# A change to a kernel

A Trainium2 kernel in Tile. Each change is traced through the code before it is run; then its result is given, and at the end why.

## The inputs

From the reference program:

~~~python
D_MODEL = 1024
BATCH = 1
SEQ = 128
DEPTH = 1
DEC_BATCH = 1
DEC_SEQ = 512
PAST_LEN = 128
GRID_W = 64
H_A = 8
DK = 64
DV = 64
W_A = H_A * DV
W_B = 512
CONV_W = 3
CHUNK = 64
D_FF = ((8 * D_MODEL // 3 + 255) // 256) * 256
N_IN = 3 * H_A * DK + W_A + 2 * H_A + 2 * H_A + 3 * W_B + 2 * D_MODEL
SPLITS = tuple(np.cumsum([3 * H_A * DK, W_A, 2 * H_A, 2 * H_A, 3 * W_B]).tolist())
EPS = 1e-6
kernel_name = "hybrid_deltanet_shortconv_diffusion_step"
_drawn_inputs = setup_inputs
def setup_inputs(seed: int = 0) -> dict:
    key = jax.random.key(seed)
    ks = jax.random.split(key, 20)
    nrm = lambda k, shape, s: jax.random.normal(k, shape, jnp.float32) * s
    dt = jnp.exp(jax.random.uniform(ks[10], (DEPTH, 2, H_A), jnp.float32,
                                    np.log(1e-3), np.log(1e-1)))
    return {
        "x_prompt": nrm(ks[0], (BATCH, SEQ, D_MODEL), 1.0),
        "x_sample": nrm(ks[1], (DEC_BATCH, DEC_SEQ, D_MODEL), 1.0),
        "state_delta": nrm(ks[2], (DEC_BATCH, DEPTH, 2, H_A, DK, DV), 0.05),
        "c": nrm(ks[3], (DEC_BATCH, D_MODEL), 1.0),
        "c_ctx": nrm(ks[4], (D_MODEL,), 1.0),
        "w_mod": nrm(ks[5], (DEPTH, D_MODEL, 6 * D_MODEL), 0.5 * D_MODEL ** -0.5),
        "b_mod": nrm(ks[6], (DEPTH, 6 * D_MODEL), 0.02),
        "norm_gains": 1.0 + nrm(ks[7], (DEPTH, 4, D_MODEL), 0.02),
        "w_in": nrm(ks[8], (DEPTH, D_MODEL, N_IN), D_MODEL ** -0.5),
        "conv_qkv": nrm(ks[9], (DEPTH, CONV_W, 3 * H_A * DK), CONV_W ** -0.5),
        "a_log": jnp.log(jax.random.uniform(ks[11], (DEPTH, 2, H_A), jnp.float32, 1.0, 16.0)),
        "dt_bias": dt + jnp.log(-jnp.expm1(-dt)),
        "onorm": 1.0 + nrm(ks[12], (DEPTH, DV), 0.02),
        "conv_sc": nrm(ks[13], (DEPTH, CONV_W, W_B), CONV_W ** -0.5),
        "w_branch_a": nrm(ks[14], (DEPTH, W_A, D_MODEL), W_A ** -0.5),
        "w_branch_b": nrm(ks[15], (DEPTH, W_B, D_MODEL), W_B ** -0.5),
        "w_out": nrm(ks[16], (DEPTH, D_MODEL, D_MODEL), D_MODEL ** -0.5),
        "w_ffn_in": nrm(ks[17], (DEPTH, D_MODEL, 2 * D_FF), D_MODEL ** -0.5),
        "w_ffn_out": nrm(ks[18], (DEPTH, D_FF, D_MODEL), D_FF ** -0.5),
    }
def setup_inputs(seed=0):
    import zlib
    import numpy as np
    out = dict(_drawn_inputs(seed))
    spreads = {}
    factors = {'state_delta': 8.0, 'onorm': 8.0}
    for name, (base, spread) in spreads.items():
        noise = np.random.default_rng([zlib.crc32(name.encode()), seed]).standard_normal(out[name].shape)
        drawn = base * np.exp(spread * noise) if base else spread * noise
        out[name] = __import__('jax').numpy.asarray(drawn.astype(out[name].dtype))
    for name, factor in factors.items():
        out[name] = (out[name] * factor).astype(out[name].dtype)
    return out
~~~

## The kernel

This version passes the check below. Parts that the changes do not touch are left out, as marked.

~~~python
# ... lines 1 to 4 stand in the diff
import concourse.tile as tile
from concourse import mybir
F32 = mybir.dt.float32
F32R = mybir.dt.float32r
I32 = mybir.dt.int32
AF = mybir.ActivationFunctionType
ALU = mybir.AluOpType
AX = mybir.AxisListType
PSUM = bass.MemoryType.PSUM
DRAM = bass.MemoryType.DRAM
P = 128
D = 1024
KT = D // P
CTX = 128
LAT = 512
TOK = CTX + LAT
NT = TOK // P
HALF = TOK // 2
# ... lines 23 to 26 left out
DFF = 2816
FT = DFF // P
EPS = 1e-6
NEG = -1.0e30
NIN_T = 45
class Kernel:
    def __init__(self, ctx, tc, ins, outs, dbg=None):
        self.tc, self.nc, self.ctx = tc, tc.nc, ctx
        self.I, self.O = ins, outs
        self.dbg = dbg or (lambda name, ap: None)
    def split(self, raw, shape, tag, pool=None, bufs=None):
        nc = self.nc
        pool = pool or self.wpool
        kw = {} if bufs is None else {"bufs": bufs}
        hi = pool.tile(shape, F32R, name=tag + "h", tag=tag + "h", **kw)
        lo = pool.tile(shape, F32R, name=tag + "l", tag=tag + "l", **kw)
        n = shape[1] // 2
        for s in (slice(0, n), slice(n, 2 * n)):
            nc.scalar.copy(out=hi[:, s], in_=raw[:, s])
# ... lines 46 to 52 stand in the diff
        nc = self.nc
        xh = pool.tile([P, n], F32, name=tag + "xh", tag=tag + "xh")
        t = pool.tile([P, n], F32, name=tag + "t", tag=tag + "t")
        nc.vector.tensor_scalar(out=xh, in0=x, scalar1=-0.5, scalar2=None, op0=ALU.mult)
        nc.vector.tensor_scalar(out=out.bitcast(I32), in0=x.bitcast(I32), scalar1=-0.5,
                                scalar2=1597463007.0, op0=ALU.mult, op1=ALU.add)
        for _ in range(3):
            nc.vector.tensor_tensor(out=t, in0=out, in1=out, op=ALU.mult)
            nc.vector.tensor_tensor(out=t, in0=t, in1=xh, op=ALU.mult)
            nc.vector.scalar_tensor_tensor(out=out, in0=t, scalar=1.5, in1=out,
                                           op0=ALU.add, op1=ALU.mult)
    def mm3(self, out, ah, al, bh, bl, start, stop):
        mm = self.nc.tensor.matmul
        mm(out, lhsT=ah, rhs=bh, start=start, stop=False)
        mm(out, lhsT=ah, rhs=bl, start=False, stop=False)
        mm(out, lhsT=al, rhs=bh, start=False, stop=stop)
    def gemm_cm(self, w, xT, half, kt=KT):
        ps = self.psd.tile([P, 512], F32, name="d", tag="d")[:, 0:HALF]
        sl = slice(half * HALF, (half + 1) * HALF)
        for k in range(kt):
            self.mm3(ps, w[0][:, k, :], w[1][:, k, :], xT[0][:, k, sl], xT[1][:, k, sl],
                     k == 0, k == kt - 1)
        return ps
    def constants(self):
# ... lines 77 to 81 left out
        ident = c.tile([P, P], F32, name="ident")
        nc.gpsimd.affine_select(out=ident, in_=ones, pattern=[[-1, P]], compare_op=ALU.is_equal,
                                fill=0.0, base=0, channel_multiplier=1)
        self.ident = ident
# ... lines 86 to 111 left out
    def cond(self):
        nc = self.nc
        cv = self.cst.tile([P, KT, 2], F32, name="cv")
        nc.sync.dma_start(out=cv, in_=self.I["c2"])
        th = self.cst.tile([P, KT, 2], F32, name="cth")
        nc.scalar.activation(out=th, in_=cv, func=AF.Tanh, scale=0.5)
        nc.vector.tensor_scalar(out=th, in0=th, scalar1=0.5, scalar2=0.5, op0=ALU.mult, op1=ALU.add)
        nc.vector.tensor_tensor(out=cv, in0=cv, in1=th, op=ALU.mult)
        cs = self.cst.tile([P, KT, 4], F32R, name="cs")
# ... lines 121 to 162 stand in the diff
                                            in1=self.gains[:, gain, :].unsqueeze(2).broadcast_to([P, KT, 2]),
                                            op0=ALU.add, op1=ALU.mult)
        return s
    def rstd(self, xs, pool, tag, eps=EPS, scale=1.0 / D):
        nc = self.nc
        acc = pool.tile([P, len(xs)], F32, name=tag + "acc", tag=tag + "acc", bufs=2)
        for i, x in enumerate(xs):
            junk = pool.tile([P, x.shape[-1]], F32, name=tag + "junk", tag=tag + "junk", bufs=1)
            nc.scalar.activation(out=junk, in_=x, func=AF.Square, accum_out=acc[:, i:i + 1])
        v = pool.tile([P, 1], F32, name=tag + "v", tag=tag + "v", bufs=2)
        if len(xs) == 2:
            nc.vector.tensor_tensor(out=v, in0=acc[:, 0:1], in1=acc[:, 1:2], op=ALU.add)
            nc.vector.tensor_scalar(out=v, in0=v, scalar1=scale, scalar2=eps, op0=ALU.mult, op1=ALU.add)
        else:
            nc.vector.tensor_scalar(out=v, in0=acc, scalar1=scale, scalar2=eps, op0=ALU.mult, op1=ALU.add)
# ... lines 178 to 202 stand in the diff
        pw = self.psw.tile([P, 1024], F32, name="w", tag="w")
        for t in range(NT):
            nc.tensor.transpose(pw[:, t * P:(t + 1) * P], rows[:, t * P:(t + 1) * P], self.ident)
        par = c.tile([P, 2, 16], F32, name="par")
# ... lines 207 to 213 stand in the diff
                                in1=pv[:, :, 0:16], op=ALU.add)
        nc.vector.tensor_scalar(out=x[:, :, 16:32], in0=pv[:, :, 16:32], scalar1=-1.0, scalar2=None, op0=ALU.mult)
        nc.vector.scalar_tensor_tensor(out=u, in0=x, scalar=-1.0, in1=x, op0=ALU.mult, op1=ALU.max)
        nc.scalar.activation(out=u, in_=u, func=AF.Exp, scale=-1.0)
        nc.vector.tensor_scalar(out=w1, in0=u, scalar1=1.0, scalar2=None, op0=ALU.add)
# ... lines 219 to 232 left out
        pg = self.psw.tile([P, 1024], F32, name="w", tag="w")
# ... lines 234 to 257 left out
        egl = c.tile([P, 2, NT, H], F32, name="egl")
        for c2 in range(2):
# ... lines 260 to 266 stand in the diff
            nc.tensor.matmul(pr[32:40, s], lhsT=g[:, 1, t, :], rhs=self.tri[:, 1, :], start=True, stop=True)
            nc.tensor.matmul(pr[64:72, s], lhsT=g[:, 1, t, :], rhs=self.tri[:, 1, :], start=True, stop=False)
            nc.tensor.matmul(pr[64:72, s], lhsT=lnb[:, 1, t, :], rhs=self.ident, start=False, stop=True)
        scr = self.dram.tile([3, 2, H, NT, 64], F32, name="scr")
# ... lines 271 to 279 left out
    def conv(self, src, taps, i, y, off, nrow, ctx):
# ... lines 281 to 288 left out
        if ctx:
            nc.vector.scalar_tensor_tensor(out=y[:, 64:65], in0=src[:, 63:64], scalar=taps[:, 0, i:i + 1],
                                           in1=y[:, 64:65], op0=ALU.mult, op1=ALU.add)
            nc.vector.scalar_tensor_tensor(out=y[:, 63:64], in0=src[:, 64:65], scalar=taps[:, 2, i:i + 1],
                                           in1=y[:, 63:64], op0=ALU.mult, op1=ALU.add)
    def qkv(self, p, hT):
        nc = self.nc
        out = []
# ... lines 297 to 303 stand in the diff
                nc.scalar.activation(out=y[:, o:o + HALF], in_=ps, func=AF.Copy, scale=self.taps[:, 1, i:i + 1])
                self.conv(ps, self.taps, i, y, o, 5, h == 0)
            th = self.ab.tile([P, TOK], F32, name="th", tag="dt", bufs=2)
            nc.scalar.activation(out=th, in_=y, func=AF.Tanh, scale=0.5)
            nc.vector.scalar_tensor_tensor(out=y, in0=th, scalar=1.0, in1=y, op0=ALU.add, op1=ALU.mult)
# ... lines 309 to 315 stand in the diff
        T5 = lambda a: a.rearrange("p (t h x) -> p t h x", t=NT, h=2)
# ... lines 317 to 326 left out
        for j in range(2):
            sq = dn.tile([P, TOK], F32, name="sq", tag="t25")
# ... lines 329 to 338 left out
        for n_, (a, r) in enumerate((("eGB", rk), ("eT", rk), ("eG", rq))):
            for d in range(2):
                nc.vector.tensor_tensor(out=fac[:, n_, d], in0=g[a][:, d, :, h2], in1=r, op=ALU.mult)
        for d in range(2):
            nc.vector.tensor_scalar(out=fac[:, 3, d], in0=g["beta"][:, d, :, h2], scalar1=0.5, scalar2=None, op0=ALU.mult)
        qh = dn.tile([P, TOK], F32, name="qh", tag="t25")
# ... lines 345 to 353 stand in the diff
            nc.vector.tensor_tensor(out=qt[:, :, :, d, :], in0=T5(q), in1=bc(fac[:, 2, d], 64), op=ALU.mult)
            nc.vector.tensor_tensor(out=kl[:, d], in0=T5(k), in1=bc(fac[:, 1, d], 64), op=ALU.mult)
            nc.vector.tensor_tensor(out=bv[:, d], in0=T5(v), in1=bc(fac[:, 3, d], 64), op=ALU.mult)
        kqT = dn.tile([P, 2, TOK], F32, name="kqT", tag="kb")
        for j, x in enumerate((kh, qh)):
            pw = self.psw.tile([P, 1024], F32, name="w", tag="w")
# ... lines 360 to 373 stand in the diff
                                  in_=g["scr"][i, c2, h2].rearrange("h t x -> (h t x)").unsqueeze(0).broadcast_to([64, TOK]))
        pc = lambda a, d: bc(g[a][:, d, :, h2].rearrange("p t h -> p h t"), 64)
        sub = lambda o, a, b: nc.vector.tensor_tensor(out=o, in0=a, in1=b, op=ALU.subtract)
# ... lines 377 to 410 left out
        Md, E = self.Md, self.E
# ... lines 412 to 417 left out
        B = dn.tile([P, 32, 32], F32, name="blk", tag="kb")
        X = dn.tile([P, 32, 32], F32, name="X", tag="qx")
        tmp = dn.tile([P, 256], F32, name="otmp")
# ... lines 421 to 438 left out
        for c2 in range(2):
            s0 = slice(c2 * 64, c2 * 64 + 32)
            s1 = slice(c2 * 64 + 32, c2 * 64 + 64)
# ... lines 442 to 447 left out
        for c2 in range(2):
            s0 = slice(c2 * 64, c2 * 64 + 32)
            s1 = slice(c2 * 64 + 32, c2 * 64 + 64)
# ... lines 451 to 455 left out
            nc.scalar.activation(out=Ev[s0, 0, :, 32:64], in_=pw[s0, 0:320].rearrange("p (m x) -> p m x", x=32),
                                 func=AF.Copy, scale=-1.0)
            nc.vector.tensor_scalar(out=Ev[s1, 1, :, 0:32], in0=pw[s1, 0:320].rearrange("p (m x) -> p m x", x=32),
                                    scalar1=-1.0, scalar2=None, op0=ALU.mult)
# ... lines 460 to 466 stand in the diff
        bc = lambda a, n: a.unsqueeze(len(a.shape)).broadcast_to(list(a.shape) + [n])
        wT = dn.tile([P, 2, NT, 2, 64], F32, name="wT")
        for c2 in range(2):
            s = slice(c2 * 64, c2 * 64 + 64)
# ... lines 471 to 480 left out
        for part in range(2):
# ... lines 482 to 495 left out
        st = self.I["state"]
# ... lines 497 to 500 left out
        for s_ in range(8):
            ns = 2 if s_ < 2 else 1
            hf = s_ % 2
            ps = self.pss.tile([P, 512], F32, name="s", tag="s")
# ... lines 505 to 519 left out
            xs = [x for x in range(ns) if not (x == 0 and s_ == 7)]
# ... lines 521 to 549 left out
        sq = dn.tile([P, TOK], F32, name="sq", tag="o25")
# ... lines 551 to 564 left out
    def zgate(self, p, hT):
        nc = self.nc
        w = self.load_w(self.I["w_in"][13 + p], [P, KT, P])
        for h in range(2):
            s = slice(h * HALF, (h + 1) * HALF)
            ps = self.gemm_cm(w, hT, h)
            th = self.ab.tile([P, HALF], F32, name="zt", tag="dt", bufs=2)
            nc.scalar.activation(out=th, in_=ps, func=AF.Tanh, scale=0.5)
            nc.vector.scalar_tensor_tensor(out=self.zf[:, p, s], in0=th, scalar=1.0, in1=ps, op0=ALU.add, op1=ALU.mult)
    def short(self, i, hT):
        nc = self.nc
        ab = self.ab
        wc = self.load_w(self.I["w_in"][17 + 3 * i], [P, KT, P])
        cx = ab.tile([P, TOK], F32, name="cx", tag="dt", bufs=2)
        y = ab.tile([P, TOK], F32, name="cy", tag="dt", bufs=2)
        for h in range(2):
            ps = self.gemm_cm(wc, hT, h)
            nc.scalar.copy(out=cx[:, h * HALF:(h + 1) * HALF], in_=ps)
        wx = self.load_w(self.I["w_in"][18 + 3 * i], [P, KT, P])
        for h in range(2):
            s = slice(h * HALF, (h + 1) * HALF)
            ps = self.gemm_cm(wx, hT, h)
            nc.vector.tensor_tensor(out=cx[:, s], in0=cx[:, s], in1=ps, op=ALU.mult)
        nc.scalar.activation(out=y, in_=cx, func=AF.Copy, scale=self.tapsc[:, 1, i:i + 1])
        self.conv(cx, self.tapsc, i, y, 0, 10, True)
        wb = self.load_w(self.I["w_in"][19 + 3 * i], [P, KT, P])
        for h in range(2):
            s = slice(h * HALF, (h + 1) * HALF)
# ... lines 593 to 655 stand in the diff
                x = self.qkv(p, hT)
                with first():
                    pre[p] = self.prepare(p, x)
# ... lines 659 to 673 stand in the diff
            self.zgate(3, hT)
# ... lines 675 to 786 stand in the diff
    r["x_prompt"] = f("x_prompt").reshape(CTX, D)
    r["x_sample"] = f("x_sample").reshape(LAT, D)
    r["state"] = f("state_delta").reshape(2, H, DK, DK)
    c2 = np.stack([f("c_ctx").reshape(D), f("c").reshape(D)], axis=-1)
# ... lines 791 to 799 left out
    tiles = [ba]
# ... lines 801 to 808 left out
    r["w_in"] = np.stack([tl(t) for t in tiles])
    r["conv_qkv"] = f("conv_qkv").reshape(3, 12, P).transpose(2, 0, 1)
    r["conv_sc"] = f("conv_sc").reshape(3, 4, P).transpose(2, 0, 1)
    r["a_log"] = f("a_log").reshape(1, 16)
    r["dt_bias"] = f("dt_bias").reshape(1, 16)
    on = f("onorm").reshape(DK)
# ... lines 815 to 827 stand in the diff
    r["sel"] = sel
    return {k: np.ascontiguousarray(v) for k, v in r.items()}
_OUTS = {"y_prompt": (CTX, D), "y_sample": (LAT, D), "state": (2, H, DK, DK)}
def build(nc, arrays, dbg=None):
    ins = {n: nc.dram_tensor(f"in_{n}_dram", a.shape, mybir.dt.from_np(a.dtype), kind="ExternalInput").ap()
           for n, a in arrays.items()}
    outs = {n: nc.dram_tensor(f"out_{n}_dram", s, F32, kind="ExternalOutput").ap() for n, s in _OUTS.items()}
# ... lines 835 to 845 left out
~~~

## The check

Each version is built for the chip and then run in the instruction-level simulator with its race detector on. The run must end, and the outputs must be finite and agree with the reference within bounds. A version can fail by a data race, a semaphore race, a deadlock, NaN or inf, wrong values, a read of memory that it has not written, or a refusal by the build. The simulator fills memory that was never written with NaN and refuses most reads of bytes that still belong to an earlier tile. Tile gives a tile its slot at its first write; tiles of one tag take their slots in the order in which the code first writes them, while other ready work may be reordered; a deadlock over slots is found when the kernel is built.

## Change 1, to the kernel above

~~~diff
--- before.py
+++ after.py
@@ -1,4 +1,4 @@
-import math
+import itertools
 from contextlib import ExitStack
 import numpy as np
 import concourse.bass as bass
@@ -46,7 +46,7 @@
             nc.vector.tensor_tensor(out=lo[:, s], in0=raw[:, s], in1=hi[:, s].bitcast(F32), op=ALU.subtract)
         return hi, lo
     def load_w(self, src, shape):
-        raw = self.wpool.tile(shape, F32, name="wr", tag="wr")
+        raw = self.wpool.tile(shape, F32, name="wr", tag="wr", bufs=2)
         self.nc.sync.dma_start(out=raw, in_=src)
         return self.split(raw, shape, "w")
     def rsqrt(self, out, x, pool, n, tag):
@@ -121,42 +121,41 @@
         nc.scalar.copy(out=cs[:, :, 0:2], in_=cv)
         nc.vector.tensor_tensor(out=cs[:, :, 2:4], in0=cv, in1=cs[:, :, 0:2].bitcast(F32), op=ALU.subtract)
         self.cs = cs
-    def mod_rows(self, blk):
-        nc = self.nc
-        ps = [self.psd.tile([P, 512], F32, name="d", tag="d") for _ in range(2)]
+    def mod_job(self, blk, alloc, finish, load=None):
+        nc = self.nc
+        ps = [alloc(), alloc()]
         for k in range(KT):
-            w = self.load_w(self.I["w_mod"][blk, k], [P, D])
+            w = (load or self.load_w)(self.I["w_mod"][blk, k], [P, D])
             for h in range(2):
                 for i in range(2):
                     nc.tensor.matmul(ps[h][0:4, :], lhsT=self.cs[:, k, :], rhs=w[i][:, h * 512:(h + 1) * 512],
                                      start=(k == 0 and i == 0), stop=(k == KT - 1 and i == 1))
+            if k < KT - 1:
+                yield
         for h in range(2):
-            row = self.cst.tile([5, 512], F32, name="mrow", tag="mrow", bufs=1)
+            row = self.cst.tile([5, 512], F32, name="mrow", tag="mrow", bufs=2)
             nc.sync.dma_start(out=row[4:5, :], in_=self.I["b_mod"][blk, :, h * 512:(h + 1) * 512])
             nc.scalar.copy(out=row[0:4, :], in_=ps[h][0:4, :])
-            yield h, row
-    def mod_cm(self, blk, name):
-        nc = self.nc
-        out = self.cst.tile([P, KT, 2], F32, name=name)
-        for h, row in self.mod_rows(blk):
+            finish(h, row)
+        yield
+    def cm_finish(self, out):
+        nc = self.nc
+        def f(h, row):
             ps = self.psd.tile([P, 512], F32, name="d", tag="d")
             for k in range(4):
                 nc.tensor.matmul(ps[:, 2 * k:2 * k + 2], lhsT=row[:, k * P:(k + 1) * P], rhs=self.selb[:, :, 0],
                                  start=True, stop=True)
             nc.scalar.copy(out=out[:, 4 * h:4 * h + 4, :], in_=ps[:, 0:8].rearrange("p (k v) -> p k v", v=2))
-        return out
-    def mod_tm(self, blk, gain, name):
-        nc = self.nc
-        out = self.gtp.tile([P, 2, D], F32, name=name, tag="gt")
-        g = self.gtp.tile([P, D], F32, name="grow", tag="grow")
-        nc.sync.dma_start(out=g, in_=self.I["gains_row"][gain:gain + 1].broadcast_to([P, D]))
-        for h, row in self.mod_rows(blk):
+        return f
+    def tm_finish(self, out, g):
+        nc = self.nc
+        def f(h, row):
             s = slice(h * 512, (h + 1) * 512)
             for v in range(2):
                 ps = self.psd.tile([P, 512], F32, name="d", tag="d")
                 nc.tensor.matmul(ps, lhsT=self.selb[:, v, :], rhs=row, start=True, stop=True)
                 nc.vector.tensor_tensor(out=out[:, v, s], in0=g[:, s], in1=ps, op=ALU.mult)
-        return out
+        return f
     def scale_of(self, sc, gain, name):
         s = self.cst.tile([P, KT, 2], F32, name=name)
         self.nc.vector.scalar_tensor_tensor(out=s, in0=sc, scalar=1.0,
@@ -178,25 +177,11 @@
         r = pool.tile([P, 1], F32, name=tag + "r", tag=tag + "r", bufs=2)
         self.rsqrt(r, v, pool, 1, tag)
         return r
-    def norm_T(self, xn, scale, shift, hT, alloc, tmp):
-        nc = self.nc
-        for k in range(KT):
-            f = tmp.tile([P, TOK], F32, name="hf", tag="hf", bufs=2)
-            for v, tiles in ((0, range(0, 1)), (1, range(1, NT))):
-                ps = alloc()
-                n = len(tiles) * P
-                for i, t in enumerate(tiles):
-                    nc.tensor.transpose(ps[:, i * P:(i + 1) * P], xn[t][:, k * P:(k + 1) * P], self.ident)
-                o = 0 if v == 0 else CTX
-                nc.scalar.activation(out=f[:, o:o + n], in_=ps[:, 0:n], func=AF.Identity,
-                                     scale=scale[:, k, v:v + 1], bias=shift[:, k, v:v + 1])
-            nc.vector.tensor_copy(out=hT[0][:, k, :], in_=f)
-            nc.vector.tensor_tensor(out=hT[1][:, k, :], in0=f, in1=hT[0][:, k, :].bitcast(F32), op=ALU.subtract)
     def gates(self, hT):
         nc = self.nc
         c = self.gat
         w = self.load_w(self.I["w_in"][0], [P, KT, P])
-        rows = self.dn.tile([P, TOK], F32, name="barows", tag="t25")
+        rows = self.da.tile([P, TOK], F32, name="barows", tag="t25")
         for h in range(2):
             ps = self.gemm_cm(w, hT, h)
             nc.scalar.copy(out=rows[:, h * HALF:(h + 1) * HALF], in_=ps)
@@ -207,7 +192,7 @@
         nc.sync.dma_start(out=par[:, 0, :], in_=self.I["dt_bias"].broadcast_to([P, 16]))
         nc.sync.dma_start(out=par[:, 1, :], in_=self.I["a_log"].broadcast_to([P, 16]))
         nc.scalar.activation(out=par[:, 1, :], in_=par[:, 1, :], func=AF.Exp)
-        gtmp = self.dn.tile([P, 4, NT, 32], F32, name="gtmp", tag="t25")
+        gtmp = self.da.tile([P, 4, NT, 32], F32, name="gtmp", tag="t25")
         x, u, w1, l = (gtmp[:, i] for i in range(4))
         pv = pw[:, 0:TOK].rearrange("p (t x) -> p t x", x=P)
         nc.vector.tensor_tensor(out=x[:, :, 0:16], in0=par[:, 0, :].unsqueeze(1).broadcast_to([P, NT, 16]),
@@ -260,7 +245,7 @@
             nc.scalar.activation(out=egl[:, c2].rearrange("p t h -> p (t h)"), in_=pl[:, c2 * 512:c2 * 512 + n],
                                  func=AF.Exp)
         pr = self.psw.tile([P, 1024], F32, name="w", tag="w")
-        rsb = self.dn.tile([P, TOK], F32, name="rsb", tag="t25")
+        rsb = self.da.tile([P, TOK], F32, name="rsb", tag="t25")
         for t in range(NT):
             s = slice(t * P, (t + 1) * P)
             nc.tensor.matmul(pr[0:8, s], lhsT=g[:, 0, t, :], rhs=self.tri[:, 0, :], start=True, stop=True)
@@ -297,7 +282,7 @@
         for j in range(3):
             w = self.load_w(self.I["w_in"][1 + 3 * p + j], [P, KT, P])
             i = 4 * j + p
-            y = self.ab.tile([P, TOK], F32, name="cm", tag="cm", bufs=4)
+            y = self.da.tile([P, TOK], F32, name="cm", tag="cm", bufs=4)
             for h in range(2):
                 ps = self.gemm_cm(w, hT, h)
                 o = h * HALF
@@ -309,7 +294,7 @@
             out.append(y)
         return out
     def prepare(self, p, qkv):
-        nc, dn, g = self.nc, self.dn, self.g
+        nc, dn, dc, g = self.nc, self.da, self.dc, self.g
         mm = nc.tensor.matmul
         h2 = slice(2 * p, 2 * p + 2)
         bc = lambda a, n: a.unsqueeze(len(a.shape)).broadcast_to(list(a.shape) + [n])
@@ -345,9 +330,9 @@
         kh = dn.tile([P, TOK], F32, name="kh", tag="t25")
         nc.vector.tensor_tensor(out=T5(kh), in0=T5(k), in1=bc(rk, 64), op=ALU.mult)
         nc.vector.tensor_tensor(out=T5(qh), in0=T5(q), in1=bc(rq, 64), op=ALU.mult)
-        kt = dn.tile([P, 2, NT, 2, 64], F32, name="kt")
-        kl = dn.tile([P, 2, NT, 2, 64], F32, name="kl", bufs=2)
-        bv = dn.tile([P, 2, NT, 2, 64], F32, name="bv")
+        kt = dc.tile([P, 2, NT, 2, 64], F32, name="kt")
+        kl = dc.tile([P, 2, NT, 2, 64], F32, name="kl", bufs=2)
+        bv = dc.tile([P, 2, NT, 2, 64], F32, name="bv")
         qt = dn.tile([P, NT, 2, 2, 64], F32, name="qt", tag="qx")
         for d in range(2):
             nc.vector.tensor_tensor(out=kt[:, d], in0=T5(k), in1=bc(fac[:, 0, d], 64), op=ALU.mult)
@@ -360,14 +345,14 @@
             for t in range(NT):
                 nc.tensor.transpose(pw[:, t * P:(t + 1) * P], x[:, t * P:(t + 1) * P], self.ident)
             nc.scalar.copy(out=kqT[:, j, :], in_=pw[:, 0:TOK])
-        qtT = dn.tile([P, 2, NT, P], F32, name="qtT", bufs=2)
+        qtT = dc.tile([P, 2, NT, P], F32, name="qtT", bufs=2)
         for hd in range(2):
             pw = self.psw.tile([P, 1024], F32, name="w", tag="w")
             for t in range(NT):
                 nc.tensor.transpose(pw[:, t * P:(t + 1) * P], qt[:, t, hd].rearrange("p d x -> p (d x)"), self.ident)
             nc.scalar.copy(out=qtT[:, hd].rearrange("p t x -> p (t x)"), in_=pw[:, 0:TOK])
         em = dn.tile([P, 2, 2, NT, 64], F32, name="em")
-        ea = dn.tile([P, 2, 2, NT, 64], F32, name="ea", bufs=2)
+        ea = dc.tile([P, 2, 2, NT, 64], F32, name="ea", bufs=2)
         for c2 in range(2):
             for t_, d, i in ((em, 0, 0), (em, 1, 2), (ea, 0, 0), (ea, 1, 1)):
                 nc.sync.dma_start(out=t_[c2 * 64:c2 * 64 + 64, d].rearrange("p h t x -> p (h t x)"),
@@ -460,7 +445,7 @@
         self.dbg(f"E{p}", E)
         return dict(kt=kt, kl=kl, bv=bv, qtT=qtT, ea=ea)
     def scan(self, p, pre):
-        nc, dn, g, E = self.nc, self.dn, self.g, self.E
+        nc, dn, g, E = self.nc, self.dc, self.g, self.E
         kt, kl, bv, qtT, ea = (pre[n] for n in ("kt", "kl", "bv", "qtT", "ea"))
         mm = nc.tensor.matmul
         h2 = slice(2 * p, 2 * p + 2)
@@ -593,63 +578,89 @@
             ps = self.gemm_cm(wb, hT, h)
             nc.vector.tensor_tensor(out=y[:, s], in0=y[:, s], in1=ps, op=ALU.mult)
         nc.sync.dma_start(out=self.ybd[i], in_=y)
+    def gate_th(self, i, hT):
+        nc = self.nc
+        w = self.load_w(self.I["w_in"][29 + i], [P, KT, P])
+        t = self.ab.tile([P, TOK], F32, name="gt", tag="dt", bufs=2)
+        for h in range(2):
+            ps = self.gemm_cm(w, hT, h)
+            nc.scalar.activation(out=t[:, h * HALF:(h + 1) * HALF], in_=ps, func=AF.Tanh, scale=0.5)
+        nc.sync.dma_start(out=self.thd[i], in_=t)
     def run(self):
-        nc, tc, ctx, I, O = self.nc, self.tc, self.ctx, self.I, self.O
+        nc, tc, I, O = self.nc, self.tc, self.I, self.O
         pool = lambda st, name, bufs=1, **kw: st.enter_context(
             tc.tile_pool(name=name, bufs=bufs, **({} if kw.get("space") == DRAM else {"reuse_waits": "tile"}), **kw))
+        stack = lambda *a, **kw: (lambda st: (st, pool(st, *a, **kw)))(ExitStack())
+        ctx = self.ctx
         self.cst = pool(ctx, "cst")
-        self.wpool = pool(ctx, "wp", 2)
         self.dram = pool(ctx, "dram", 1, space=DRAM)
         self.psd = pool(ctx, "psd", 3, space=PSUM)
-        hst = ExitStack()
-        hp = pool(hst, "hp", side="right")
-        newhT = lambda: [hp.tile([P, KT, TOK], F32R, name=f"hT{i}", tag=f"hT{i}") for i in range(2)]
-        hT = newhT()
-        self.constants()
-        self.cond()
-        xrow = lambda t: I["x_prompt"] if t == 0 else I["x_sample"][(t - 1) * P:t * P]
-        x1d = self.dram.tile([NT, P, D], F32, name="x1d")
-        mid = ExitStack()
-        self.ab = pool(mid, "ab", side="right")
+        wst, self.wpool = stack("wp", 2)
+        abst, self.ab = stack("ab", side="right")
+        hst, hp = stack("hp", side="right")
+        hT = [hp.tile([P, KT, TOK], F32R, name=f"hT{i}") for i in range(2)]
         self.zf = self.ab.tile([P, 4, TOK], F32, name="zf")
         self.ybd = self.dram.tile([4, P, TOK], F32, name="ybd")
+        self.thd = self.dram.tile([16, P, TOK], F32, name="thd")
+        x1d = self.dram.tile([NT, P, D], F32, name="x1d")
+        xrow = lambda t: I["x_prompt"] if t == 0 else I["x_sample"][(t - 1) * P:t * P]
+        cm = {n: self.cst.tile([P, KT, 2], F32, name=n) for n in ("sh1", "sc1", "sh2", "sc2")}
         with ExitStack() as st:
             xp = pool(st, "xp")
-            psn = pool(st, "psn", 4, space=PSUM)
-            xn = []
+            psn = pool(st, "psn", 3, space=PSUM)
+            psm = pool(st, "psm", 2, space=PSUM)
+            self.cond()
+            xs = []
             for t in range(NT):
                 x = xp.tile([P, D], F32, name=f"x{t}")
                 nc.sync.dma_start(out=x, in_=xrow(t))
-                r = self.rstd([x], xp, "n1")
-                nc.vector.tensor_scalar(out=x, in0=x, scalar1=r, scalar2=None, op0=ALU.mult)
-                xn.append(x)
-            sh1 = self.mod_cm(0, "sh1")
-            sc1 = self.mod_cm(1, "sc1")
-            s1 = self.scale_of(sc1, 0, "s1")
-            self.dbg("sh1", sh1)
-            self.norm_T(xn, s1, sh1, hT, lambda: psn.tile([P, 512], F32, name="n", tag="n"), xp)
+                xs.append(x)
+            self.constants()
+            def load(src, shape):
+                raw = xp.tile(shape, F32, name="mr", tag="mr", bufs=5)
+                nc.sync.dma_start(out=raw, in_=src)
+                return self.split(raw, shape, "w")
+            for blk, n in enumerate(("sh1", "sc1")):
+                for _ in self.mod_job(blk, lambda: psm.tile([P, 512], F32, name="m", tag="m"), self.cm_finish(cm[n]), load):
+                    pass
+            s1 = self.scale_of(cm["sc1"], 0, "s1")
+            xT = xp.tile([P, KT, TOK], F32, name="xT")
+            with tc.high_priority(offset=100000):
+                for t in range(NT):
+                    r = self.rstd([xs[t]], xp, "n1")
+                    nc.vector.tensor_scalar(out=xs[t], in0=xs[t], scalar1=r, scalar2=None, op0=ALU.mult)
+                    for g in range(2):
+                        ps = psn.tile([P, 512], F32, name="n", tag="n")
+                        for i in range(4):
+                            k = 4 * g + i
+                            nc.tensor.transpose(ps[:, i * P:(i + 1) * P], xs[t][:, k * P:(k + 1) * P], self.ident)
+                        nc.scalar.copy(out=xT[:, 4 * g:4 * g + 4, t * P:(t + 1) * P],
+                                       in_=ps.rearrange("p (k x) -> p k x", x=P))
+            for k in range(KT):
+                for v, s in ((0, slice(0, CTX)), (1, slice(CTX, TOK))):
+                    nc.vector.tensor_scalar(out=xT[:, k, s], in0=xT[:, k, s], scalar1=s1[:, k, v:v + 1],
+                                            scalar2=cm["sh1"][:, k, v:v + 1], op0=ALU.mult, op1=ALU.add)
+                nc.scalar.copy(out=hT[0][:, k, :], in_=xT[:, k, :])
+                nc.vector.tensor_tensor(out=hT[1][:, k, :], in0=xT[:, k, :], in1=hT[0][:, k, :].bitcast(F32), op=ALU.subtract)
         self.dbg("hT", hT[0].bitcast(F32))
         with ExitStack() as st:
             self.gat = pool(st, "gat")
-            self.dn = pool(st, "dn")
+            class Tags:
+                def __init__(s, p, n):
+                    s.p, s.n = p, n
+                def tile(s, shape, dt, name=None, tag=None, bufs=None):
+                    tag = tag or name
+                    return s.p.tile(shape, dt, name=name, tag=tag, bufs=bufs or s.n.get(tag, 1))
+            da = pool(st, "da")
+            self.da = Tags(da, {"t25": 5})
+            self.dc = Tags(pool(st, "dc", side="right"), {"o25": 2})
             self.psw = pool(st, "psw", 1, space=PSUM)
             self.psv = pool(st, "psv", 1, space=PSUM)
             self.pss = pool(st, "pss", 1, space=PSUM)
-            self.dnbufs = 7
-            orig = self.dn
-            class Ring:
-                def tile(s, shape, dt, name=None, tag=None, bufs=None, **kw):
-                    if tag in ("t25", "o25"):
-                        bufs = {"t25": 5, "o25": 2}[tag]
-                    if tag is None:
-                        tag = name
-                    return orig.tile(shape, dt, name=name, tag=tag, bufs=bufs or 1, **kw)
-            self.dn = Ring()
-            self.E = orig.tile([P, 2, 2, NT, 64], F32, name="E")
+            self.E = self.dc.tile([P, 2, 2, NT, 64], F32, name="E")
             nc.gpsimd.memset(self.E, 0.0)
-            self.Md = orig.tile([P, 32, 32], F32, name="Md")
+            self.Md = da.tile([P, 32, 32], F32, name="Md")
             nc.gpsimd.memset(self.Md, 0.0)
-            self.gates(hT)
             first = lambda: tc.high_priority(offset=100000)
             pre = {}
             def prep(p):
@@ -659,15 +670,16 @@
             def scan(p):
                 with first():
                     self.scan(p, pre[p])
+            self.gates(hT)
             prep(0)
             self.zgate(0, hT)
             scan(0)
             prep(1)
             self.zgate(1, hT)
+            self.short(0, hT)
             scan(1)
             prep(2)
             self.zgate(2, hT)
-            self.short(0, hT)
             self.short(1, hT)
             scan(2)
             prep(3)
@@ -675,112 +687,186 @@
             scan(3)
             self.short(2, hT)
             self.short(3, hT)
-        with ExitStack() as st:
-            self.gtp = pool(st, "gt1")
-            gt1 = self.mod_tm(2, 1, "gt1")
-            sh2 = self.mod_cm(3, "sh2")
-            sc2 = self.mod_cm(4, "sc2")
-            s2 = self.scale_of(sc2, 2, "s2")
-            psa = pool(st, "psa", 5, space=PSUM)
-            mp = pool(st, "mp")
-            mh = mp.tile([P, KT, TOK], F32R, name="mh")
-            ml = mp.tile([P, KT, TOK], F32R, name="ml")
-            bst = ExitStack()
-            bp = pool(bst, "bp", side="right")
-            self.dbg("ya", self.zf)
-            ya = self.split(self.zf, [P, 4, TOK], "ya", bp)
-            ybr = bp.tile([P, 4, TOK], F32, name="ybr")
-            nc.sync.dma_start(out=ybr, in_=self.ybd.rearrange("i p t -> p i t"))
-            yb = self.split(ybr, [P, 4, TOK], "yb", bp)
-            for j in range(KT):
-                wa = self.load_w(I["w_in"][29 + 2 * j], [P, KT, P])
-                th = []
-                for n in range(2):
-                    w = wa if n == 0 else self.load_w(I["w_in"][30 + 2 * j], [P, KT, P])
-                    t_ = bp.tile([P, TOK], F32, name="bth", tag="bth", bufs=2)
-                    for h in range(2):
-                        ps = self.gemm_cm(w, hT, h)
-                        nc.scalar.activation(out=t_[:, h * HALF:(h + 1) * HALF], in_=ps, func=AF.Tanh, scale=0.5)
-                    th.append(t_)
-                wb = self.load_w(I["w_br"][j], [P, 8, P])
-                m = bp.tile([P, TOK], F32, name="bm", tag="bm", bufs=1)
+            for i in range(16):
+                self.gate_th(i, hT)
+        hst.close()
+        gst, gp = stack("gp")
+        mst, mp = stack("mp")
+        bst, bp = stack("bp", side="right")
+        gt1 = gp.tile([P, 2, D], F32, name="gt1")
+        grow = gp.tile([P, D], F32, name="grow")
+        nc.sync.dma_start(out=grow, in_=I["gains_row"][1:2].broadcast_to([P, D]))
+        pmst, psm = stack("psm", 2, space=PSUM)
+        ma = lambda: psm.tile([P, 512], F32, name="m", tag="m")
+        fill = itertools.chain(self.mod_job(2, ma, self.tm_finish(gt1, grow)), self.mod_job(3, ma, self.cm_finish(cm["sh2"])),
+                               self.mod_job(4, ma, self.cm_finish(cm["sc2"])))
+        mh = mp.tile([P, KT, TOK], F32R, name="mh")
+        ml = mp.tile([P, KT, TOK], F32R, name="ml")
+        ybr = bp.tile([P, 4, TOK], F32, name="ybr")
+        nc.sync.dma_start(out=ybr, in_=self.ybd.rearrange("i p t -> p i t"))
+        yb = self.split(ybr, [P, 4, TOK], "yb", bp, 1)
+        ya = self.split(self.zf, [P, 4, TOK], "ya", bp, 1)
+        for j in range(KT):
+            wb = self.load_w(I["w_br"][j], [P, 8, P])
+            th = []
+            for n in range(2):
+                t_ = bp.tile([P, TOK], F32, name="bth", tag="bth", bufs=4)
+                nc.sync.dma_start(out=t_, in_=self.thd[2 * j + n])
+                th.append(t_)
+            for n, y in ((1, yb), (0, ya)):
                 for h in range(2):
                     s = slice(h * HALF, (h + 1) * HALF)
-                    for n, y in enumerate((ya, yb)):
-                        ps = self.gemm_cm([w_[:, 4 * n:4 * n + 4, :] for w_ in wb], y, h, 4)
-                        t_ = th[n]
-                        nc.vector.scalar_tensor_tensor(out=t_[:, s], in0=t_[:, s], scalar=1.0, in1=ps, op0=ALU.add, op1=ALU.mult)
-                nc.vector.tensor_tensor(out=m, in0=th[0], in1=th[1], op=ALU.add)
-                nc.scalar.copy(out=mh[:, j, :], in_=m)
-                nc.vector.tensor_tensor(out=ml[:, j, :], in0=m, in1=mh[:, j, :].bitcast(F32), op=ALU.subtract)
-            bst.close()
-            mid.close()
-            bp = pool(st, "bp2", side="right")
-            yt = [bp.tile([P, D], F32, name=f"yt{t}") for t in range(NT)]
-            for hf in range(2):
-                acc = [psa.tile([P, 512], F32, name="acc", tag="acc") for _ in range(NT)]
-                for k in range(KT):
-                    w = self.load_w(I["w_out"][hf, k], [P, 512])
-                    for t in range(NT):
-                        s = slice(t * P, (t + 1) * P)
-                        self.mm3(acc[t], mh[:, k, s], ml[:, k, s], w[0], w[1], k == 0, k == KT - 1)
+                    ps = self.gemm_cm([w_[:, 4 * n:4 * n + 4, :] for w_ in wb], y, h, 4)
+                    nc.vector.scalar_tensor_tensor(out=th[n][:, s], in0=th[n][:, s], scalar=1.0, in1=ps,
+                                                   op0=ALU.add, op1=ALU.mult)
+            m = th[1]
+            nc.vector.tensor_tensor(out=m, in0=th[0], in1=th[1], op=ALU.add)
+            nc.scalar.copy(out=mh[:, j, :], in_=m)
+            nc.vector.tensor_tensor(out=ml[:, j, :], in0=m, in1=mh[:, j, :].bitcast(F32), op=ALU.subtract)
+            for _ in range(3):
+                next(fill, None)
+        s2 = self.scale_of(cm["sc2"], 2, "s2")
+        pmst.close()
+        bst.close()
+        abst.close()
+        h2st, hp = stack("hp2", side="right")
+        h2 = [hp.tile([P, KT, TOK], F32R, name=f"h2T{i}") for i in range(2)]
+        bst, bp = stack("bp2", side="right")
+        past, psa = stack("psa", 5, space=PSUM)
+        yt = [bp.tile([P, D], F32, name=f"yt{t}") for t in range(NT)]
+        def load_o(src):
+            raw = self.wpool.tile([P, 2, 512], F32, name="wr", tag="wr", bufs=2)
+            nc.sync.dma_start(out=raw, in_=src)
+            return self.split(raw, [P, 2, 512], "wo", bp, 4)
+        acc = [psa.tile([P, 512], F32, name="acc", tag="acc") for _ in range(NT)]
+        for kk in range(4):
+            w = load_o(I["w_out"][0, kk])
+            for i in range(2):
+                k = 2 * kk + i
                 for t in range(NT):
-                    nc.scalar.copy(out=yt[t][:, hf * 512:(hf + 1) * 512], in_=acc[t])
-            for t in range(NT):
+                    s = slice(t * P, (t + 1) * P)
+                    self.mm3(acc[t], mh[:, k, s], ml[:, k, s], w[0][:, i], w[1][:, i], k == 0, k == KT - 1)
+        for t in range(NT):
+            nc.scalar.copy(out=yt[t][:, 0:512], in_=acc[t])
+        ws = [load_o(I["w_out"][1, kk]) for kk in range(4)]
+        for t in range(NT):
+            s = slice(t * P, (t + 1) * P)
+            v = min(t, 1)
+            acc = psa.tile([P, 512], F32, name="acc", tag="acc")
+            for k in range(KT):
+                w = ws[k // 2]
+                self.mm3(acc, mh[:, k, s], ml[:, k, s], w[0][:, k % 2], w[1][:, k % 2], k == 0, k == KT - 1)
+            with tc.high_priority(offset=100000):
+                nc.scalar.copy(out=yt[t][:, 512:1024], in_=acc)
                 r = self.rstd([yt[t]], bp, "n2", eps=4 * EPS)
                 xx = bp.tile([P, D], F32, name="xx", tag="xx", bufs=2)
                 nc.sync.dma_start(out=xx, in_=xrow(t))
-                nc.vector.scalar_tensor_tensor(out=yt[t], in0=yt[t], scalar=r, in1=gt1[:, min(t, 1), :], op0=ALU.mult, op1=ALU.mult)
+                nc.vector.scalar_tensor_tensor(out=yt[t], in0=yt[t], scalar=r, in1=gt1[:, v, :], op0=ALU.mult, op1=ALU.mult)
                 nc.vector.tensor_tensor(out=yt[t], in0=yt[t], in1=xx, op=ALU.add)
                 nc.sync.dma_start(out=x1d[t], in_=yt[t])
                 r = self.rstd([yt[t]], bp, "n3")
                 nc.vector.tensor_scalar(out=yt[t], in0=yt[t], scalar1=r, scalar2=None, op0=ALU.mult)
-            h2 = newhT()
-            self.norm_T(yt, s2, sh2, h2, lambda: psa.tile([P, 512], F32, name="acc", tag="acc"), bp)
-        with ExitStack() as st:
-            fp = pool(st, "fp")
-            psa = pool(st, "psa2", 5, space=PSUM)
-            ah = fp.tile([P, FT, TOK], F32R, name="ah")
-            al = fp.tile([P, FT, TOK], F32R, name="al")
-            for j in range(FT):
-                wg = self.load_w(I["w_ffn_in"][2 * j], [P, KT, P])
-                wu = self.load_w(I["w_ffn_in"][2 * j + 1], [P, KT, P])
-                for h in range(2):
-                    s = slice(h * HALF, (h + 1) * HALF)
-                    pg = self.gemm_cm(wg, h2, h)
-                    pu = self.gemm_cm(wu, h2, h)
-                    a = fp.tile([P, HALF], F32, name="fa", tag="fa", bufs=2)
-                    nc.scalar.activation(out=a, in_=pg, func=AF.Silu)
-                    nc.vector.tensor_tensor(out=a, in0=a, in1=pu, op=ALU.mult)
-                    nc.scalar.copy(out=ah[:, j, s], in_=a)
-                    nc.vector.tensor_tensor(out=al[:, j, s], in0=a, in1=ah[:, j, s].bitcast(F32), op=ALU.subtract)
-            hst.close()
-            fq = pool(st, "fq", side="right")
-            self.gtp = fq
-            gt2 = self.mod_tm(5, 3, "gt2")
-            y0 = fq.tile([P, NT, 512], F32, name="y0")
-            for hf in range(2):
-                acc = [psa.tile([P, 512], F32, name="acc", tag="acc") for _ in range(NT)]
-                for k in range(FT):
-                    w = self.load_w(I["w_ffn_out"][hf, k], [P, 512])
-                    for t in range(NT):
-                        s = slice(t * P, (t + 1) * P)
-                        self.mm3(acc[t], ah[:, k, s], al[:, k, s], w[0], w[1], k == 0, k == FT - 1)
-                if hf == 0:
-                    for t in range(NT):
-                        nc.scalar.copy(out=y0[:, t, :], in_=acc[t])
+                f = bp.tile([P, KT, P], F32, name="hf", tag="hf", bufs=1)
+                for g in range(2):
+                    ps = psa.tile([P, 512], F32, name="acc", tag="acc")
+                    for i in range(4):
+                        k = 4 * g + i
+                        nc.tensor.transpose(ps[:, i * P:(i + 1) * P], yt[t][:, k * P:(k + 1) * P], self.ident)
+                    for i in range(4):
+                        k = 4 * g + i
+                        nc.scalar.activation(out=f[:, k, :], in_=ps[:, i * P:(i + 1) * P], func=AF.Identity,
+                                             scale=s2[:, k, v:v + 1], bias=cm["sh2"][:, k, v:v + 1])
+                nc.vector.tensor_copy(out=h2[0][:, :, s], in_=f)
+                nc.vector.tensor_tensor(out=h2[1][:, :, s], in0=f, in1=h2[0][:, :, s].bitcast(F32), op=ALU.subtract)
+        past.close()
+        bst.close()
+        mst.close()
+        gst.close()
+        wst.close()
+        wst, self.wpool = stack("wf", 4)
+        fst, fp = stack("fp")
+        past, psa = stack("psa2", 5, space=PSUM)
+        row2 = fp.tile([5, D], F32, name="row2")
+        fill = self.mod_job(5, lambda: psa.tile([P, 512], F32, name="acc", tag="acc"),
+                            lambda h, row: nc.scalar.copy(out=row2[:, h * 512:(h + 1) * 512], in_=row))
+        ah = [fp.tile([P, TOK], F32R, name=f"ah{j}") for j in range(FT)]
+        al = [fp.tile([P, TOK], F32R, name=f"al{j}") for j in range(FT)]
+        ws = {}
+        def ffn(j, h):
+            s = slice(h * HALF, (h + 1) * HALF)
+            if j not in ws:
+                ws[j] = [self.load_w(I["w_ffn_in"][2 * j + i], [P, KT, P]) for i in range(2)]
+            pg, pu = (self.gemm_cm(w, h2, h) for w in ws[j])
+            a = fp.tile([P, HALF], F32, name="fa", tag="fa", bufs=2)
+            nc.scalar.activation(out=a, in_=pg, func=AF.Silu)
+            nc.vector.tensor_tensor(out=a, in0=a, in1=pu, op=ALU.mult)
+            nc.scalar.copy(out=ah[j][:, s], in_=a)
+            nc.vector.tensor_tensor(out=al[j][:, s], in0=a, in1=ah[j][:, s].bitcast(F32), op=ALU.subtract)
+        for j, h in [(0, 0), (1, 0), (0, 1), (1, 1)] + [(j, h) for j in range(2, FT) for h in range(2)]:
+            ffn(j, h)
+            if j > 3 and h:
+                next(fill, None)
+        for _ in fill:
+            pass
+        h2st.close()
+        fq_st, fq = stack("fq", side="right")
+        gt2 = fq.tile([P, 2, D], F32, name="gt2")
+        grow = fq.tile([P, D], F32, name="grow2")
+        nc.sync.dma_start(out=grow, in_=I["gains_row"][3:4].broadcast_to([P, D]))
+        y0 = fq.tile([P, NT, 512], F32, name="y0")
+        sq = fq.tile([P, NT, 2], F32, name="sq4")
+        def load_f(src):
+            raw = self.wpool.tile([P, 2, 512], F32, name="wr", tag="wr", bufs=2)
+            nc.sync.dma_start(out=raw, in_=src)
+            return self.split(raw, [P, 2, 512], "w")
+        def part(acc, w, kk, t):
+            s = slice(t * P, (t + 1) * P)
+            for i in range(2):
+                k = 2 * kk + i
+                self.mm3(acc, ah[k][:, s], al[k][:, s], w[0][:, i], w[1][:, i], k == 0, k == FT - 1)
+        TAIL = 4
+        NK = FT // 2
+        acc = [psa.tile([P, 512], F32, name="acc", tag="acc") for _ in range(NT)]
+        for kk in range(NK):
+            w = load_f(I["w_ffn_out"][0, kk])
             for t in range(NT):
-                r = self.rstd([y0[:, t, :], acc[t]], fq, "n4")
-                xx = fq.tile([P, D], F32, name="fx", tag="fx", bufs=1)
+                part(acc[t], w, kk, t)
+        for h in range(2):
+            self.tm_finish(gt2, grow)(h, row2[:, h * 512:(h + 1) * 512])
+        for t in range(NT):
+            junk = fq.tile([P, 512], F32, name="junk", tag="junk", bufs=1)
+            nc.scalar.activation(out=junk, in_=acc[t], func=AF.Square, accum_out=sq[:, t, 0:1])
+            nc.vector.tensor_tensor(out=y0[:, t, :], in0=gt2[:, min(t, 1), 0:512], in1=acc[t], op=ALU.mult)
+        acc = [psa.tile([P, 512], F32, name="acc", tag="acc") for _ in range(NT)]
+        for kk in range(NK - TAIL):
+            w = load_f(I["w_ffn_out"][1, kk])
+            for t in range(NT):
+                part(acc[t], w, kk, t)
+        ws = [load_f(I["w_ffn_out"][1, kk]) for kk in range(NK - TAIL, NK)]
+        for t in range(NT):
+            for i, w in enumerate(ws):
+                part(acc[t], w, NK - TAIL + i, t)
+            with tc.high_priority(offset=100000):
+                xx = fq.tile([P, D], F32, name="fx", tag="fx", bufs=2)
                 nc.sync.dma_start(out=xx, in_=x1d[t])
-                for hf in range(2):
-                    s = slice(hf * 512, (hf + 1) * 512)
-                    o = fq.tile([P, 512], F32, name="fo", tag="fo", bufs=2)
-                    nc.vector.scalar_tensor_tensor(out=o, in0=(y0[:, t, :] if hf == 0 else acc[t]), scalar=r,
-                                                   in1=gt2[:, min(t, 1), s], op0=ALU.mult, op1=ALU.mult)
-                    nc.vector.tensor_tensor(out=o, in0=o, in1=xx[:, s], op=ALU.add)
-                    dst = O["y_prompt"] if t == 0 else O["y_sample"][(t - 1) * P:t * P]
-                    nc.sync.dma_start(out=dst[:, s], in_=o)
+                junk = fq.tile([P, 512], F32, name="junk", tag="junk", bufs=1)
+                nc.scalar.activation(out=junk, in_=acc[t], func=AF.Square, accum_out=sq[:, t, 1:2])
+                v = fq.tile([P, 1], F32, name="v4", tag="v4", bufs=2)
+                r = fq.tile([P, 1], F32, name="r4", tag="r4", bufs=2)
+                nc.vector.tensor_tensor(out=v, in0=sq[:, t, 0:1], in1=sq[:, t, 1:2], op=ALU.add)
+                nc.vector.tensor_scalar(out=v, in0=v, scalar1=1.0 / D, scalar2=EPS, op0=ALU.mult, op1=ALU.add)
+                self.rsqrt(r, v, fq, 1, "n4")
+                dst = O["y_prompt"] if t == 0 else O["y_sample"][(t - 1) * P:t * P]
+                nc.vector.scalar_tensor_tensor(out=xx[:, 0:512], in0=y0[:, t, :], scalar=r, in1=xx[:, 0:512],
+                                               op0=ALU.mult, op1=ALU.add)
+                nc.sync.dma_start(out=dst[:, 0:512], in_=xx[:, 0:512])
+                o = fq.tile([P, 512], F32, name="fo", tag="fo", bufs=2)
+                nc.vector.scalar_tensor_tensor(out=o, in0=acc[t], scalar=r, in1=gt2[:, min(t, 1), 512:1024],
+                                               op0=ALU.mult, op1=ALU.mult)
+                nc.vector.tensor_tensor(out=xx[:, 512:1024], in0=xx[:, 512:1024], in1=o, op=ALU.add)
+                nc.sync.dma_start(out=dst[:, 512:1024], in_=xx[:, 512:1024])
+        for st in (fq_st, past, fst, wst):
+            st.close()
 def layout(inp):
     f = lambda n: np.asarray(inp[n])
     r = {}
@@ -815,13 +901,13 @@
     r["onorm"] = np.concatenate([on, on]).reshape(P, 1)
     wa, wb = f("w_branch_a").reshape(W, D), f("w_branch_b").reshape(W, D)
     r["w_br"] = np.stack([np.concatenate([tl(x[:, j * P:(j + 1) * P]) for x in (wa, wb)], axis=1) for j in range(KT)])
-    r["w_out"] = f("w_out").reshape(KT, P, 2, 512).transpose(2, 0, 1, 3)
+    r["w_out"] = f("w_out").reshape(KT // 2, 2, P, 2, 512).transpose(3, 0, 2, 1, 4)
     wf = f("w_ffn_in").reshape(D, 2 * DFF)
     t = []
     for j in range(FT):
         t += [tl(wf[:, j * P:(j + 1) * P]), tl(wf[:, DFF + j * P:DFF + (j + 1) * P])]
     r["w_ffn_in"] = np.stack(t)
-    r["w_ffn_out"] = f("w_ffn_out").reshape(FT, P, 2, 512).transpose(2, 0, 1, 3)
+    r["w_ffn_out"] = f("w_ffn_out").reshape(FT // 2, 2, P, 2, 512).transpose(3, 0, 2, 1, 4)
     sel = np.zeros((5, 2, P), np.float32)
     for v in range(2):
         sel[[v, 2 + v, 4], v] = 1.0
~~~

### Trace

1. Hunks in order.
 - `import math` becomes `import itertools`; `wr` gets `bufs=2`.
 - `mod_rows`, `mod_cm` and `mod_tm` become the generator `mod_job` with `cm_finish`/`tm_finish`; `mrow` goes to 2 slots.
 - `norm_T` is removed.
 - `gates`, `prepare` and `scan` move from `self.dn` to `self.da`/`self.dc`; `cm` in `qkv` leaves `ab` for `self.da`.
 - `gate_th` is new and writes DRAM tile `thd`.
 - `run` is rewritten: new pools, xT-based norm 1, interleaved `fill`, w_out and w_ffn_out in pairs of k, a tail per token tile.
 - `layout` reshapes `w_out` and `w_ffn_out`.

2. `mod_job` trips. For k=0..6 it yields after the matmuls, seven times. At k=7 it skips that yield, runs both `finish` calls, then yields: eight resumptions per job. `fill` chains blocks 2, 3, 4, so 24 are needed, and `for _ in range(3): next(fill, None)` over j=0..7 gives 24. Is the last finish reached before `s2 = self.scale_of(cm["sc2"], 2, "s2")`? The 24th call runs k=7 of block 4 and both finishes before its yield, so `sc2`, `sh2` and `gt1` are written. Block 5 gets calls at j=4..21, 18 of them, and `for _ in fill: pass` drains the rest.

3. Accumulation in `mod_job`. `ps = [alloc(), alloc()]` gives two tiles, each one bank. Each h starts with `start=(k == 0 and i == 0)` and stops at k=7, i=1. Could another group's `start` clear these bits? The Trainium skill says that a first matmul clears its whole bank in the quadrants written; PSUM tiles take whole banks, so the branch GEMMs in `psd` hit other banks. The next job's first tile reuses an `m` slot only after the previous job's `nc.scalar.copy(out=row[0:4, :], in_=ps[h][0:4, :])`, which comes earlier in the code.

4. PSUM totals. Norm phase: `psd` 3, `psn` 3, `psm` 2, in all 8. DeltaNet phase: `psn` and `psm` have closed, and `psw`, `psv`, `pss` are as before. Branch: 3+2. Output: `pmst.close()` precedes `psa` 5, so 8. FFN: `past.close()` precedes `psa2` 5, again 8.

5. Pool stacks. Left: wp, then xp (closed), then gat/da (closed), gp, mp; closed as mp, gp, wp. Right: ab, hp, dc (closed), then `hst.close()`, bp, `bst.close()`, `abst.close()`, hp2, bp2, closed bp2 then later hp2, then fq. Every close takes the top of its side. The last read of `hT` is in `gate_th(15, hT)`, before `hst.close()`; the last read of `zf` is the `ya` split, before `abst.close()`.

6. Norm 1. `cond` now runs before `constants`; its printed lines read `self.I["c2"]` and its own tiles only. `ident` is made before the transposes, and `selb` is first needed by `cm_finish`, after `constants`. For each t, two groups of four transposes fill 512 columns, and the copy goes to `xT[:, 4 * g:4 * g + 4, t * P:(t + 1) * P]`; with t=0..4, g=0,1 all 8x640 columns are written. The in-place `tensor_scalar` takes two fp32 [P,1] scalars, which VectorE allows. v=0 covers 0:128 and v=1 covers 128:640, so the condition columns match the old split.

7. `da`/`dc`. `Tags.tile` uses `bufs or s.n.get(tag, 1)`: `t25` 5, `o25` 2, `kl`, `qtT`, `ea` 2, as in the old ring, and `cm` 4, as in the old `ab`. `prepare` returns kt, kl, bv, qtT, ea, all now in `dc`, and `scan` reads those objects. Some of scan's tile calls are left out, so a tag shared by the two functions cannot be checked.

8. `gate_th`: `w_in[29 + i]`, i=0..15, reaches 44, and `NIN_T` is 45. `thd[2 * j + n]` matches the old 29+2j and 30+2j. `dt` has 2 slots; `short` holds two (cx, y), cx until its `conv` and y until its DMA to `ybd`, with no other `dt` tile between. The move of `short(0)` before `scan(1)` leaves that intact.

9. Branch combination. n=1 uses `yb` with weight columns 4..7, n=0 uses `ya` with 0..3, each into `th[n]`. `m = th[1]` is overwritten elementwise at identical addresses, after both products.

10. Output projection. New layout: `reshape(KT // 2, 2, P, 2, 512).transpose(3, 0, 2, 1, 4)` gives (half, kk, P, i, 512), so `w[0][:, i]` is k=2kk+i. `split` on [P,2,512] has n=1 and covers both halves. `woh`/`wol` hold 4: could the second half's `ws` block? For its `woh`/`wol` slots its first load waits for kk=0 matmuls of the first half, which depend on no later load. `acc` in `psa`: five, then per t one accumulator and two transposes. Each slot is freed by a reader of an earlier trip or of the same trip's earlier tile, so no cycle appears.

11. FFN. Order (0,0),(1,0),(0,1),(1,1) holds four `wh`/`wl` slots, exactly the four of `wf`; j=2 then waits on j=0, whose work is all earlier. In the last part kk=0..6, then `ws` holds kk=7..10, again four slots. `k == FT - 1` is met at kk=10, i=1, as 21. The second `acc` set needs the first set's Square and `y0` product, and the product needs `gt2`; that needs `row2`, `grow`, `selb` and one `psd` bank. `row2` is written 0:512 and 512:1024, partitions 0..4, before use.

12. Final formula: `y0` already contains gt2 times acc, and `sq[:, t, 0:1]` is taken from the raw `acc`; then `y0*r + xx`. The second half is acc*r*gt2 + xx. Both equal the old result. `xx` comes from `x1d[t]`, written in the output phase.

13. Space. Output phase: wp 24576, gp 12288, mp 40960, hp2 40960; bp2 with yt 20480, wo 32768, junk 8192, xx 8192, hf 4096: 192512 bytes plus cst. FFN: wf 10x4096=40960, row2 4096, ah/al 112640, fa 2560, hp2 40960: 201216 plus cst, against about 212,800. That leaves about 11,600 for cst. Printed cst users include mrow 4096, ident 512 and small vectors; tri and selb, if there, add about 3072. `constants` is partly left out, so this closes only as probable. fq sums to 36864 plus scalars, below hp2's 40960.

14. Weighing. No printed line shows an unwritten read, a broken group or a slot cycle. Residual risks are SBUF space in the FFN phase and unseen uses of `math`, `self.dn` or shared tags. The riskiest new access is the interleaved `fill` whose results `s2` and `gt1` feed; `for _ in range(3): next(fill, None)` closes it with exactly 24 trips. A pass is expected.

Verdict before the run: it passes the check (chance of passing: 77 in 100).

### Result

The version passed the check.

## Why change 1 passed

A near version was refused by the build:

~~~text
AssertionError: In a pool, same tags must have the same bufs, align_bytes and offset, but bufs 2 != 4 or align_bytes 32 != 32 or offset None != None for wr
  line 928, in kernel: build(nc, arrays)
  line 922, in build: Kernel(ctx, tc, ins, outs, dbg).run()
  line 831, in run: w = load_f(I["w_ffn_out"][0, kk])
  line 819, in load_f: raw = self.wpool.tile([P, 2, 512], F32, name="wr", tag="wr", bufs=2)
~~~

From that version to this one:

~~~diff
--- before.py
+++ after.py
@@ -47,5 +47,5 @@
         return hi, lo
     def load_w(self, src, shape):
-        raw = self.wpool.tile(shape, F32, name="wr", tag="wr")
+        raw = self.wpool.tile(shape, F32, name="wr", tag="wr", bufs=2)
         self.nc.sync.dma_start(out=raw, in_=src)
         return self.split(raw, shape, "w")
@@ -736,5 +736,5 @@
         yt = [bp.tile([P, D], F32, name=f"yt{t}") for t in range(NT)]
         def load_o(src):
-            raw = self.wpool.tile([P, 2, 512], F32, name="wr", tag="wr")
+            raw = self.wpool.tile([P, 2, 512], F32, name="wr", tag="wr", bufs=2)
             nc.sync.dma_start(out=raw, in_=src)
             return self.split(raw, [P, 2, 512], "wo", bp, 4)
~~~

The place that could most easily break is tag `wr` in the FFN pool. `self.wpool` is first `stack("wp", 2)` and later `stack("wf", 4)`. In `wf` two functions create `wr`: `load_w`, for `w_ffn_in` and block 5 of `mod_job`, and `load_f`, for `w_ffn_out`, which states `bufs=2`.

The rule comes from the message: in a pool, same tags must have the same bufs, align_bytes and offset. In the near version `load_w` stated no count, so in `wf` its `wr` took the pool default of 4. The first `load_f(I["w_ffn_out"][0, kk])` then asked for 2, and the build stopped with "bufs 2 != 4 ... for wr". With `name="wr", tag="wr", bufs=2` in `load_w`, both requests are 2, while `wh` and `wl` keep the default of 4.

The edit in `load_o` does not decide this. `load_o` runs only under `wp`, whose default is already 2, and the near version got past it to `load_f`.

In the starting kernel the only pool behind `load_w` was `pool(ctx, "wp", 2)`, and every printed `wr` came from `load_w`, so no second count is printed there.

On a chip. No chip run of this version is shown, and a pass in the simulator leaves that open.

The trace in hindsight. Steps 11 and 13 carried the part of the forecast that concerns `wf`: four `wh`/`wl` slots, and `10x4096=40960` for `wf`, which is 2 raw, 4 high and 4 low tiles. That sum silently uses the new `bufs=2`. Step 1 lists the edit, but no later step asks whether every `wr` in one pool states the same count, so the deciding agreement went untested.

The pass settles the space doubt of step 13 and the shared-tag doubt of step 7, both of which rested on left-out lines, as far as build and simulator go.

To carry over. When a pool behind a shared loader is replaced by one with another default `bufs`, list every tile call with the same tag in that pool and check that stated and default counts agree.
